# A change to a kernel

A Trainium2 kernel in raw Bass. Each change is traced through the code before it is run; then its result is given, and at the end why.

## The inputs

From the reference program:

~~~python
D_MODEL = 1024
BATCH = 1
SEQ = 1024
DEPTH = 1
DEC_BATCH = 8
DEC_SEQ = 16
PAST_LEN = 256
CHUNK = 64
EPS = 1e-6
SSM_HEADS = 32
SSM_HEADDIM = 64
D_INNER = SSM_HEADS * SSM_HEADDIM
D_STATE = 128
SSM_GROUPS = 8
HEADS_PER_GROUP = SSM_HEADS // SSM_GROUPS
CONV_W = 4
CONV_DIM = D_INNER + 2 * SSM_GROUPS * D_STATE
GROUP_NORM_DIM = D_INNER // SSM_GROUPS
N_HEADS = 16
N_KV = 4
HEAD_DIM = 64
Q_PER_KV = N_HEADS // N_KV
WINDOW = 128
WIN_CHUNKS = WINDOW // CHUNK
ATTN_DIM = N_HEADS * HEAD_DIM
KV_DIM = N_KV * HEAD_DIM
ATTN_SCALE = HEAD_DIM ** -0.5
PEER_HEADS = 8
N_KEYS = 128
N_EXPERTS = N_KEYS * N_KEYS
PEER_TOPK = 16
D_KEY = 256
D_HALF = D_KEY // 2
PEER_BLOCK = 256
OFF_XBC = D_INNER
OFF_DT = OFF_XBC + CONV_DIM
OFF_Q = OFF_DT + SSM_HEADS
OFF_K = OFF_Q + ATTN_DIM
OFF_V = OFF_K + KV_DIM
OFF_GATE = OFF_V + KV_DIM
IN_DIM = OFF_GATE + 2 * D_MODEL
kernel_name = "hybrid_ssd_swa_peer_stream_step"
~~~

The reference program's inputs, by name, type and shape:

~~~text
x_prompt: float32 [1, 1024, 1024]
x_sample: float32 [8, 16, 1024]
cache_attn_k: float32 [1, 8, 128, 4, 64]
cache_attn_v: float32 [1, 8, 128, 4, 64]
state_conv: float32 [1, 8, 3, 4096]
state_ssm: float32 [1, 8, 32, 64, 128]
c_prompt: float32 [1, 1024]
c_sample: float32 [8, 1024]
ada_w: float32 [1, 1024, 6144]
ada_b: float32 [1, 6144]
norm1_g: float32 [1, 1024]
w_in: float32 [1, 1024, 9760]
conv_w: float32 [1, 4, 4096]
conv_b: float32 [1, 4096]
dt_bias: float32 [1, 32]
a_log: float32 [1, 32]
d_skip: float32 [1, 32]
ssm_norm_g: float32 [1, 2048]
attn_sinks: float32 [1, 16]
w_branch_ssm: float32 [1, 2048, 1024]
w_branch_attn: float32 [1, 1024, 1024]
w_out: float32 [1, 1024, 1024]
norm2_g: float32 [1, 1024]
peer_wq: float32 [1, 1024, 2048]
peer_keys: float32 [1, 8, 2, 128, 128]
peer_u: float32 [1, 16384, 1024]
peer_v: float32 [1, 16384, 1024]
final_g: float32 [1024]
~~~

## The kernel

This version passes the check below. Parts that the changes do not touch are left out, as marked.

~~~python
import concourse.bass as bass
from concourse import mybir
from contextlib import ExitStack
P = 128
D = 1024
KD = D // P
SEQ = 1024
NB, TS = 8, 16
T = SEQ + NB * TS
NT = T // P
HALF = P // 2
NC_ = 1 + NB
EPS = 1e-6
COLS = ((0, 512), (512, 512), (1024, 128))
TB = 1536
CW = T // 3
DT = 5
ST = NT - DT
TD = DT * P
HW = TD // 2
TG_ = T - TD
H, HD, N = 32, 64, 128
G, R = 8, 4
INNER, CONV = H * HD, H * HD + 2 * G * N
TAPS = 4
NKV, QH, DH = 4, 4, 64
ATTN, KV = NKV * QH * DH, NKV * DH
PAST, CHUNK, N_KEYS = 128, 64, 128
PH, TOPK = 8, 16
HK = PH * TOPK
MZ, MG, MQ, MK, MX = INNER // P, 2 * D // P, ATTN // P, KV // P, CONV // P
TZ, TG, TQ = 0, MZ, MZ + MG
TK = TQ + MQ
NPLAIN = TK + MK
# ... lines 35 to 41 left out
ds = bass.ds
START = 1
C_ID, C_ONE, C_TRI, C_STRI, C_NEG, C_AM, C_IOTA, C_BM = 0, 128, 256, 512, 768, 1024, 1280, 1408
# ... lines 45 to 47 left out
    def __init__(self, eng, sem, per_turn=0, turn=0, before=0):
        self.eng, self.sem, self.per_turn, self.turn = eng, sem, per_turn, turn
        self.before = self.n = before
# ... lines 51 to 60 left out
def open_(nc, ctx):
# ... lines 62 to 67 left out
    def sb(name, shape, dt=F32):
        return ctx.enter_context(nc.sbuf_tensor(name, shape, dt))
    def pb(name, shape):
        return ctx.enter_context(nc.psum_tensor(name, shape, F32))
    def sem(name, n=None, at=START):
        got = [nc.alloc_semaphore(name if n is None else f"{name}{i}") for i in range(n or 1)]
        held.extend(got)
        for s in got:
            if at:
                nc.gpsimd.sem_inc(s, at)
        return got[0] if n is None else got
# ... lines 79 to 82 left out
def phase_modulation(nc, io, per):
    M = 2 * KD
    MB = 4
    with ExitStack() as ctx:
        sb, pb, sem = open_(nc, ctx)
        c = sb("cond", [P, KD, NC_])
        cs, bias, g1 = per["cond"], per["ada_b"], per["norm_g"]
        w = sb("ada_ring", [P, 2, MB, KD, P])
        raw = sb("mod_raw", [P, M, NC_])
        ps = pb("mod_psum", [P, 2, 512])
        consts_in, small_in, c_silu = sem("mod_consts_in"), sem("mod_small_in"), sem("mod_c_silu")
        w_in, mm, copied = sem("mod_w_in", 2), sem("mod_mm", 2), sem("mod_copied", 2)
# ... lines 95 to 136 left out
    for which, at in ((0, KD), (1, 4 * KD)):
# ... lines 138 to 181 left out
def phase_norm1(nc, io, per, hi, lo):
    with ExitStack() as ctx:
        sb, pb, sem = open_(nc, ctx)
        x = sb("n1_x", [P, KD, T])
        sq, tmp, rstd, out = sb("n1_sq", [P, 2, T]), sb("n1_tmp", [P, 2, T]), sb("n1_rstd", [P, T]), sb("n1_out", [P, 2, T])
        ps = pb("n1_ps", [P, TB])
        x_in = sem("n1_x_in")
# ... lines 189 to 203 left out
SPLIT = ((0, 0), (0, 1), (1, 0))
def product3(nc, ps, w, x, kt):
    for k in range(kt):
        for a, b in SPLIT:
            for c in range(3):
                last = nc.tensor.matmul(ps[:, c, 0:CW], w[a][:, k], x[b][:, k, c * CW:(c + 1) * CW],
                                        start=(k == 0 and (a, b) == SPLIT[0]), stop=(k == kt - 1 and (a, b) == SPLIT[-1]))
# ... lines 211 to 218 stand in the diff
        sb, pb, sem = open_(nc, ctx)
        w = sb("pr_w", [P, 2, KD, P])
        w2 = [sb("pr_w_" + n, [P, 2, KD, P], F32R) for n in ("hi", "lo")]
        wvd2 = [sb("pr_wvd_" + n, [P, KD, KV + H], F32R) for n in ("hi", "lo")]
        o = sb("pr_out", [P, 2, T])
        raw = sb("pr_raw", [P, 2, PADP + NB * PADS])
# ... lines 225 to 234 left out
        wm, mod_raw = sb("pr_wmod", [P, 2, KD, P]), sb("pr_mod_raw", [P, MODS, NC_])
        wm_in, mod_mm, mod_r, mod_added = sem("pr_wmod_in", 2), sem("pr_mod_mm", 2), sem("pr_mod_r", 2), sem("pr_mod_added")
        pm = pv[:, :, KV + H:KV + H + NC_]
        small_in, wvd_in = sem("pr_small_in"), sem("pr_wvd_in")
        w_hi, w_lo, wvd_hi, wvd_lo = sem("pr_w_hi", 2), sem("pr_w_lo", 2), sem("pr_wvd_hi"), sem("pr_wvd_lo")
        w_in, mm = sem("pr_w_in", 2), sem("pr_mm", 2)
        evac, stored = sem("pr_evac", 2), sem("pr_stored", 2)
# ... lines 242 to 246 left out
        @block.sync
        def _(sp):
# ... lines 249 to 265 stand in the diff
            sp.dma_start(io["v_sample"][:], vd[:, NT - 1, 0:KV]).then_inc(vstored, 16)
            for s in range(2):
                sp.wait_ge(tail_done[s], XT + START)
# ... lines 269 to 273 left out
        def _(pe):
            pe.wait_ge(wvd_lo, 1 + START)
            for t in range(NT):
                if t >= 2:
                    pe.wait_ge(vcopied, t - 1 + START)
                for k in range(KD):
                    for a, b in SPLIT:
                        last = nc.tensor.matmul(pv[:, t % 2, 0:KV + H], h[a][:, k, t * P:(t + 1) * P], wvd2[b][:, k],
                                                start=(k == 0 and (a, b) == SPLIT[0]), stop=(k == KD - 1 and (a, b) == SPLIT[-1]))
                last.then_inc(vmm, 1)
            def tile(i, s):
                pe.wait_ge(w_lo[s], i + 1 + START)
# ... lines 286 to 300 stand in the diff
            act.wait_ge(w_in[s], i * 16 + 16 + START)
            act.wait_ge(mm[s], i + START)
            nc.scalar.copy(w2[0][:, s], w[:, s]).then_inc(w_hi[s], 1)
        def rest_of_weights(dve, i, s):
            dve.wait_ge(w_hi[s], i + 1 + START)
            nc.vector.tensor_tensor(w2[1][:, s], w[:, s], w2[0][:, s].bitcast(F32), ALU.subtract).then_inc(w_lo[s], 1)
        @block.scalar
        def _(act):
            act.wait_ge(wvd_in, 16 + START)
# ... lines 310 to 316 stand in the diff
                        act.wait_ge(mm[s], i + 1 + START)
                        act.wait_ge(stored[s], i * 16 + START)
# ... lines 319 to 325 stand in the diff
                nc.scalar.copy(cut(raw[:, s, TAPS - 1:TAPS - 1 + 2 * CW]), ps[:, s, 0:2, 0:CW])
                nc.scalar.copy(raw[:, s, TAPS - 1 + 2 * CW:PADP], ps[:, s, 2, 0:SEQ - 2 * CW])
                nc.scalar.copy(raw[:, s, PADP:].rearrange("p (b t) -> p b t", t=PADS)[:, :, TAPS - 1:],
                               ps[:, s, 2, SEQ - 2 * CW:CW].rearrange("p (b t) -> p b t", t=TS)).then_inc(evac[s], 1)
                if more:
                    round_weights(act, i + (turns + 1), s)
            def give_xbc(i, s):
                act.wait_ge(conv_ready[s], i + 1 + START)
                act.wait_ge(stored[s], (i + turns) * 16 + START)
                nc.scalar.activation(o[:, s], acc2[:, s], ACT.Silu).then_inc(silu_done[s], 1)
                act.wait_ge(silu_done[s], i + 1 + START)
                act.dma_start(scr["xbc"][ds(i * 2 + s, 1)].rearrange("m p t -> p (m t)"), o[:, s]).then_inc(stored[s], 16)
# ... lines 338 to 349 left out
            for s in range(2):
                act.wait_ge(stored[s], (turns + XT) * 16 + START)
        @block.vector
        def _(dve):
            dve.wait_ge(wvd_hi, 1 + START)
            nc.vector.tensor_tensor(wvd2[1][:], wvd[:], wvd2[0][:].bitcast(F32), ALU.subtract).then_inc(wvd_lo, 1)
            for s in range(2):
                rest_of_weights(dve, 0, s)
            for t in range(NT):
                dve.wait_ge(vmm, t + 1 + START)
# ... lines 360 to 371 stand in the diff
                dve.wait_ge(mod_r[s], MODS // 2 + START)
            finish_modulation(nc, dve, per, mod_raw, MOD, MOD + MODS, mod_added)
            def convolve(i, more):
                ch = Steps(dve, chains, 12, i, before=1)
                for s in range(2):
                    if more:
                        rest_of_weights(dve, i + (turns + 1), s)
                    rp, rs = raw[:, s, 0:PADP], raw[:, s, PADP:].rearrange("p (b t) -> p b t", t=PADS)
                    dve.wait_ge(evac[s], i + turns + 1 + START)
# ... lines 381 to 404 left out
def phase_decay(nc, io, per, scr, vec):
    NP8 = NT - 1
    with ExitStack() as ctx:
        sb, pb, sem = open_(nc, ctx)
# ... lines 409 to 415 left out
        tri = [per["const"][:, C_TRI + n * P:C_TRI + (n + 1) * P] for n in range(2)]
# ... lines 417 to 440 left out
        def _(act):
            act.wait_ge(loaded, 32 + START)
            nc.scalar.activation(rate[:], rows[:, 1], ACT.Exp).then_inc(exped, 1)
            act.wait_ge(chain, 3 + START)
            nc.scalar.activation(t2[:], t1[:], ACT.Exp).then_inc(exped, 1)
# ... lines 446 to 448 left out
            nc.scalar.activation(toend[:], ps[:, 1, 0:NT * H].rearrange("p (t h) -> p t h", t=NT), ACT.Exp).then_inc(ended, 1)
        @block.tensor
        def _(pe):
            pe.wait_ge(chain, 6 + START)
            for b, (m, x) in enumerate(((tri, na), (stri, a))):
# ... lines 454 to 485 stand in the diff
        xdt_r, bk_r, seg_r, ea_r, dec_r, mt_r, cts_r = (sem("sd_" + n, 2) for n in ("xdtr", "bkr", "segr", "ear", "decr", "mtr", "ctsr"))
        y_r, s_r, y_read, h_done = (sem("sd_" + n, 2) for n in ("yr", "sr", "yread", "hdone"))
        xeb_r, sb_r, sb_done = (sem("sd_" + n, 2) for n in ("xebr", "sbr", "sbdone"))
        sq_r, var_r, root_r = (sem("sd_" + n) for n in ("sqr", "varr", "rootr"))
        y_out, y_st, hs_st, hp_st = sem("sd_yout", 2), sem("sd_yst", 2), sem("sd_hsst"), sem("sd_hpst")
        yg_r = sem("sd_yg")
# ... lines 492 to 494 left out
        tri = [per["const"][:, C_TRI + n * P:C_TRI + (n + 1) * P] for n in range(2)]
# ... lines 496 to 499 left out
        def previous(i, s, c):
            k = s * NT + c - 1
            return k % 2, i * (CH // 2) + k // 2 + 1
        SEMS_OF = (NB // 2, NB // 2 - 1)
        def sample_states_done(eng, i, s):
            q, u, _, _ = chunk(s, LAST)
            for e in range(2):
# ... lines 507 to 512 stand in the diff
            with eng.Fori(1, G // 2) as i:
                group(i, 0, (i - 1, 1))
                group(i, 1, (i, 0))
        @block.sync
        def _(sp):
            sp.dma_start(skip[:], io["d_skip"][:]).then_inc(small, 16)
            sp.dma_start(gain[:], io["ssm_g"][:]).then_inc(small, 16)
            with sp.Fori(0, G // 2) as i:
                for s in range(2):
                    g = i * 2 + s
                    sp.wait_ge(y_out[s], i + START)
# ... lines 524 to 534 stand in the diff
            def prepare(i, s, c):
# ... lines 536 to 542 stand in the diff
                pe.wait_ge(mt_r[q], u + START)
                for j in range(2):
# ... lines 545 to 555 stand in the diff
                pe.wait_ge(mt_r[q], u + 1 + START)
                pe.wait_ge(xdt_r[q], u + 1 + START)
                pe.wait_ge(cts_r[q], u + 1 + START)
                pe.wait_ge(y_read[q], u + START)
                pe.wait_ge(h_done[q], u + START)
                if c == LAST:
                    pe.wait_ge(h_in, i * 32 + (s + 1) * 16 + START)
                elif c > 0:
                    pq, n = previous(i, s, c)
                    pe.wait_ge(h_done[pq], n + START)
                for r in range(R):
# ... lines 567 to 573 left out
                    last = mm(o, xdt[:, q, r * HD:(r + 1) * HD], mt[:, q, r], start=(c == 0), stop=True, skip_group_check=(c == LAST))
                last.then_inc(y_r[q], 1)
                pe.wait_ge(bk_r[q], u + 1 + START)
                if c < LAST:
                    mm(psY[:, q, 256:512], bk[:, q], xe[:, q], start=True, stop=True).then_inc(s_r[q], 1)
                    return
                for b in range(NB):
# ... lines 581 to 598 stand in the diff
            def group(i, s, before):
                prepare(i, s, 0)
# ... lines 601 to 624 stand in the diff
                    act.wait_ge(tr[q], u + 1 + START)
                    act.wait_ge(s_r[q], u + START)
                    act.wait_ge(xdt_r[q], u + 1 + START)
                    nc.scalar.copy(bk[:, q], psT[:, q, 2 * P:3 * P]).then_inc(bk_r[q], 1)
                    act.wait_ge(cum[q], u + 1 + START)
# ... lines 630 to 653 stand in the diff
            act.wait_ge(hp_st, G * 16 + START)
        @block.gpsimd
        def _(pool):
            with pool.Fori(0, G // 2) as i:
                for s in range(2):
                    for c in range(NT):
                        q, u, ms, at = chunk(s, c)
                        u = i * (CH // 2) + u
# ... lines 662 to 668 stand in the diff
            v = nc.vector
            PER = 2 * (2 + (LAST - 1) + NB + 1)
# ... lines 671 to 689 stand in the diff
                    u = i * (CH // 2) + u
                    scaled = lambda out, kind: v.tensor_tensor(
# ... lines 692 to 698 stand in the diff
                    scaled(xdt, 2)
                    scaled(xe, 3).then_inc(xdt_r[q], 1)
                def masked(c):
                    q, u, ms, at = chunk(s, c)
# ... lines 703 to 705 left out
                    dve.wait_ge(y_r[q], u + START)
                    v.tensor_tensor(mt[:, q], dec[:, q], psT[:, q, 3 * P:4 * P].unsqueeze(1).to_broadcast([P, R, P]), ALU.mult).then_inc(mt_r[q], 1)
                def after(c):
                    q, u, ms, at = chunk(s, c)
                    u = i * (CH // 2) + u
                    dve.wait_ge(y_r[q], u + 1 + START)
# ... lines 712 to 720 left out
                    elif c < LAST:
                        hv = hp[:].rearrange("p (r d) -> p r d", d=HD)
                        pq, n = previous(i, s, c)
                        dve.wait_ge(h_done[pq], n + START)
                        ch.link(v.tensor_tensor(hv, hv, ea[:, q, :, P - 1:P].to_broadcast([P, R, HD]), ALU.mult))
                        v.tensor_tensor(hp[:], hp[:], psY[:, q, 256:512], ALU.add).then_inc(h_done[q], 1)
                    else:
                        dve.wait_ge(xdt_r[q], u + 1 + START)
                        dve.wait_ge(h_in, g * 16 + 16 + START)
                        def rows_of(b):
                            e, n = b % 2, b // 2
                            dve.wait_ge(sb_r[e], g * SEMS_OF[e] + n + START)
                            v.tensor_scalar(xeb[:, e], xe[:, q], per["const"][:, C_BM + b:C_BM + b + 1], None, ALU.mult).then_inc(xeb_r[e], 1)
                        def update(b):
                            e, n = b % 2, b // 2
                            hv = h0[:, b].rearrange("p (r d) -> p r d", d=HD)
                            ch.link(v.tensor_tensor(hv, hv, ea[:, q, :, b * TS + TS - 1:(b + 1) * TS].to_broadcast([P, R, HD]), ALU.mult))
                            if b < NB - 1:
                                dve.wait_ge(sb_r[e], g * SEMS_OF[e] + n + 1 + START)
                            else:
                                dve.wait_ge(s_r[q], u + 1 + START)
                            v.tensor_tensor(h0[:, b], h0[:, b], psR[:, e, 0:W], ALU.add).then_inc(h_done[q] if b == NB - 1 else sb_done[e], 1)
                        rows_of(0)
                        for b in range(NB):
                            if b < NB - 1:
                                rows_of(b + 1)
                            update(b)
                before(0)
                masked(0)
                for c in range(NT):
                    if c < LAST:
                        before(c + 1)
                    after(c)
                    if last and c == 3:
# ... lines 755 to 763 stand in the diff
            ch.close()
            with dve.Fori(1, G // 2) as i:
                ch = Steps(dve, chain, PER, i, before=-1)
# ... lines 767 to 770 left out
def phase_attention(nc, io, per, scr):
    SCALE = DH ** -0.5
    LAST = NT - 1
    K2 = 2 * P
    with ExitStack() as ctx:
        sb, pb, sem = open_(nc, ctx)
# ... lines 777 to 821 left out
        def _(pe):
            mm = nc.tensor.matmul
            def scores(i, s, c):
# ... lines 825 to 829 left out
                if c < LAST:
                    lo = P if c == 0 else 0
                    for r in range(QH):
                        last = mm(psS[:, q, r, lo:K2], qT[:, s, r, c * P:(c + 1) * P], kT[:, s, (c - 1) * P + lo:(c + 1) * P], start=True, stop=True)
                else:
                    pe.wait_ge(qs_r[s], i + 1 + START)
                    for b in range(NB):
                        at = slice(SEQ + b * TS, SEQ + (b + 1) * TS)
# ... lines 838 to 974 left out
def phase_split_product(nc, io, per, name, src, weights, kt, extras, scale, dst):
    with ExitStack() as ctx:
        sb, pb, sem = open_(nc, ctx)
        x = [sb(f"{name}_x_{n}", [P, kt, T], F32R) for n in ("hi", "lo")]
        w = [sb(f"{name}_w_{n}", [P, 2, kt, P], F32R) for n in ("hi", "lo")]
        w_new = sb(f"{name}_w_new", [P, kt, P])
        ex = sb(f"{name}_extras", [P, len(extras), T])
        out = sb(f"{name}_out", [P, 2, T])
        g1 = sb(f"{name}_gate", [P, 2, NC_])
        ps = pb(f"{name}_ps", [P, 2, 3, 512])
# ... lines 985 to 990 stand in the diff
        block = begin(nc, ctx)
        @block.sync
        def _(sp):
            def load_weights(i, s):
                sp.wait_ge(w_lo[1 - s], i + s + START)
                sp.dma_start(w_new[:], weights[ds(i * 2 + s, 1)].rearrange("m p k c -> p (m k) c")).then_inc(w_in[s], 16)
            def load_extras(i, s):
                sp.wait_ge(done[1 - s], i + s + START)
                for n, tile in enumerate(extras):
                    sp.dma_start(ex[:, n], tile(i * 2 + s)).then_inc(ex_in[s], 16)
            load_weights(0, 0)
            for k in range(kt):
                if k >= 2:
                    sp.wait_ge(x_lo, k - 1 + START)
                sp.dma_start(out[:, k % 2], src[k]).then_inc(x_in[k % 2], 16)
# ... lines 1006 to 1013 left out
        def _(act):
            def high_weights(i, s):
# ... lines 1016 to 1021 stand in the diff
            high_weights(0, 0)
            for k in range(kt):
                act.wait_ge(x_in[k % 2], k // 2 * 16 + 16 + START)
                nc.scalar.copy(x[0][:, k], out[:, k % 2]).then_inc(x_hi, 1)
# ... lines 1026 to 1034 stand in the diff
        @block.tensor
        def _(pe):
            for k in range(kt):
# ... lines 1038 to 1054 left out
        def _(dve):
            v = nc.vector
            def low_weights(i, s):
                dve.wait_ge(w_hi[s], i + 1 + START)
                v.tensor_tensor(w[1][:, s], w_new[:], w[0][:, s].bitcast(F32), ALU.subtract).then_inc(w_lo[s], 1)
            def finish(i, s):
                m = i * 2 + s
                if scale == "modulation":
                    v.tensor_copy(g1[:, s], per["mod"][:, ds(m + 2 * KD, 1)].rearrange("p m c -> p (m c)")).then_inc(gate_r[s], 1)
# ... lines 1064 to 1069 stand in the diff
                    v.tensor_scalar(out[:, s, 2 * CW:SEQ], ps[:, s, 2, 0:SEQ - 2 * CW], g1[:, s, 0:1], None, ALU.mult)
                    v.tensor_tensor(samples(out[:, s]), ps[:, s, 2, SEQ - 2 * CW:CW].rearrange("p (b t) -> p b t", t=TS),
                                    g1[:, s, 1:NC_].unsqueeze(2).to_broadcast([P, NB, TS]), ALU.mult).then_inc(scaled[s], 1)
                else:
                    v.tensor_tensor(cut(out[:, s]), banks(ps[:, s]), cut(ex[:, 0]), ALU.mult).then_inc(scaled[s], 1)
                if adds:
                    dve.wait_ge(scaled[s], i + 1 + START)
                    v.tensor_tensor(out[:, s], out[:, s], ex[:, len(extras) - 1], ALU.add).then_inc(done[s], 1)
            low_weights(0, 0)
            for k in range(kt):
                dve.wait_ge(x_hi, k + 1 + START)
                v.tensor_tensor(x[1][:, k], out[:, k % 2], x[0][:, k].bitcast(F32), ALU.subtract).then_inc(x_lo, 1)
# ... lines 1082 to 1088 left out
def phase_merge(nc, io, per, scr):
    tile_of = lambda array, first: lambda m: array[ds(m + first, 1)].rearrange("m p t -> p (m t)")
    phase_split_product(nc, io, per, "ms", scr["ynorm"], io["w_ssm"], INNER // P, [tile_of(scr["plain"], TG)], "gate", scr["branch"])
# ... lines 1092 to 1095 left out
def phase_peer(nc, io, per, scr):
    with ExitStack() as ctx:
        per = dict(per, late=ctx.enter_context(nc.sbuf_tensor("late_const", [P, L_N], F32)))
        hd = [ctx.enter_context(nc.sbuf_tensor("hd_" + n, [P, KD, TD], F32R)) for n in ("hi", "lo")]
        rows = ctx.enter_context(nc.sbuf_tensor("h_rows", [P, ST, D], F32))
        at = ctx.enter_context(nc.sbuf_tensor("picked_at", [P, ST, HK], U32))
# ... lines 1102 to 1110 left out
def phase_norm2(nc, io, per, scr, hd, hg, rows):
    with ExitStack() as ctx:
        sb, pb, sem = open_(nc, ctx)
        x = sb("n2_x", [P, KD, T])
        sq, tmp, rstd, out = sb("n2_sq", [P, 2, T]), sb("n2_tmp", [P, 2, T]), sb("n2_rstd", [P, T]), sb("n2_out", [P, 2, T])
        ps, pst = pb("n2_ps", [P, TB]), pb("n2_pst", [P, 2, ST, P])
        late_in, x_in, squared, summed, rooted, chain, made, turned, kept = (
# ... lines 1118 to 1195 left out
        sb, pb, sem = open_(nc, ctx)
# ... lines 1197 to 1212 left out
        k_in, w_hi, w_lo, mm, q_r, sc_mm, sc_r, done = (sem("pk_" + n, HALVES) for n in ("kin", "whi", "wlo", "mm", "qr", "scmm", "scr", "done"))
        chain, e_in, e_out, out_r, w_in = (sem("pk_" + n) for n in ("chain", "ein", "eout", "outr", "win"))
# ... lines 1215 to 1219 left out
        def tile_of(n, s, k):
            return (n * 2 + s) * TURNS + k, k % RING, (n * 2 + s) * (TURNS // RING) + k // RING
# ... lines 1222 to 1435 left out
    S = 4
    US, UP = NBAT // S, NBAT // 2
    with ExitStack() as ctx:
        sb, pb, sem = open_(nc, ctx)
# ... lines 1440 to 1443 left out
        cur_r, stored, ev = sem("gt_cur_r", 2), sem("gt_stored", 2), sem("gt_ev", 2)
        hot_r, weighed, weighed_too, mm = (sem("gt_" + n, S) for n in ("hot", "weighed", "weighed_too", "mm"))
# ... lines 1446 to 1517 left out
def phase_experts(nc, io, per, scr, hd, rows, at, share):
# ... lines 1519 to 1526 left out
    GE = GB * E
    with ExitStack() as ctx:
        sb, pb, sem = open_(nc, ctx)
# ... lines 1530 to 1820 left out
def finish_output(nc, io, per, scr, acc, acc_g):
    LP = SEQ - TD
    with ExitStack() as ctx:
        sb, pb, sem = open_(nc, ctx)
        x = sb("fo_x", [P, KD, T])
        fg = sb("fo_g", [P, KD])
        sq, rstd, y = sb("fo_sq", [P, 2, T]), sb("fo_rstd", [P, T]), sb("fo_y", [P, 2, T])
        late = sb("fo_late", [P, 2, P])
        ps, pst = pb("fo_ps", [P, TB]), pb("fo_pst", [P, 2, ST * P])
        x_in, x_r, y_st, y_r = sem("fo_xin"), sem("fo_xr"), sem("fo_yst", 2), sem("fo_yr")
# ... lines 1831 to 1890 left out
def build(nc, io, outs):
    io = dict(io, **outs)
    with ExitStack() as ctx:
        sb, pb, sem = open_(nc, ctx)
        dram = lambda name, shape: nc.dram_tensor(name, shape, F32, kind="Internal").ap()
        scr = {
            "plain": dram("scr_plain", [NPLAIN, P, T]), "xbc": dram("scr_xbc", [MX, P, T]),
            "vd": dram("scr_vd", [P, NT, KV + H]), "ynorm": dram("scr_ynorm", [INNER // P, P, T]),
            "attn": dram("scr_attn", [ATTN // P, P, T]), "merged": dram("scr_merged", [KD, P, T]), "branch": dram("scr_branch", [KD, P, T]),
            "x1": dram("scr_x1", [KD, P, T]), "gate": dram("scr_gate", [P, TD // HALF, N_KEYS, HALF]), "u_rows": dram("scr_u_rows", [N_KEYS * P, D]),
        }
        per = {"mod": sb("mod", [P, 6 * KD, NC_]),
               "gain": sb("gain", [P, 2, KD, NC_]), "eps": sb("eps", [P, 1]),
               "cond": sb("cond_silu", [P, KD, NC_]), "ada_b": sb("ada_bias", [P, 6 * KD]), "norm_g": sb("norm_gains", [P, 2, KD])}
        nc.vector.memset(per["eps"][:], EPS)
        with nc.sbuf_tensor("const", [P, C_N], F32) as const:
            front = dict(per, const=const)
            phase_modulation(nc, io, front)
# ... lines 1909 to 1915 stand in the diff
        phase_peer(nc, io, per, scr)
def kernel(**inputs):
# ... lines 1918 to 1941 left out
    w_in = a["w_in"][0]
# ... lines 1943 to 1951 left out
        "ada_w": tiles(a["ada_w"][0]), "ada_b": col(a["ada_b"][0], 6 * KD),
        "norm_g": np.stack([col(a["norm1_g"][0], KD), col(a["norm2_g"][0], KD)], 1),
        "final_g": col(a["final_g"], KD),
        "w_main": tiles(np.concatenate([cols(0, INNER), cols(off_g, 2 * D), cols(off_q, ATTN), cols(off_k, KV), cols(off_xbc, CONV)], 1)),
# ... lines 1956 to 1978 left out
    feed, io = {}, {}
    for name, v in arrays.items():
        feed["in_" + name] = np.ascontiguousarray(v)
        io[name] = nc.dram_tensor("in_" + name, feed["in_" + name].shape, F32, kind="ExternalInput").ap()
# ... lines 1983 to 1998 left out
~~~

## The check

Each version is built for the chip and then run in the instruction-level simulator with its race detector on. The run must end, and the outputs must be finite and agree with the reference within bounds. A version can fail by a data race, a semaphore race, a deadlock, NaN or inf, wrong values, a read of memory that it has not written, or a refusal by the build. The simulator fills memory that was never written with NaN and refuses most reads of bytes that still belong to an earlier tile.

## Change 1, to the kernel above

~~~diff
--- before.py
+++ after.py
@@ -211,8 +211,9 @@
     return last
 def phase_projection(nc, io, per, h, scr):
     MOD, MODS = 2 * KD, 4 * KD
-    runs = ((TZ, MZ, ACT.Silu), (TG, MG, ACT.Sigmoid), (TQ, MQ + MK, ACT.Copy))
-    turns = NPLAIN // 2
+    runs = ((0, MZ, ACT.Silu, 0), (MZ, MQ + MK, ACT.Copy, MG))
+    turns = (MZ + MQ + MK) // 2
+    ZT = MZ // 2
     XT = MX // 2
     PADP, PADS = TAPS - 1 + SEQ, TAPS - 1 + TS
     with ExitStack() as ctx:
@@ -249,17 +250,18 @@
             sp.dma_start(wvd[:], io["w_vdt"][:]).then_inc(wvd_in, 16)
             sp.dma_start(hist[:], io["conv_hist"][:]).then_inc(small_in, 16)
             sp.dma_start(cw[:], io["conv_w"][:]).then_inc(small_in, 16)
-            def load(i, s):
+            def load(i, s, skipped):
                 sp.wait_ge(w_lo[s], i + START)
-                sp.dma_start(w[:, s], io["w_main"][ds(i * 2 + s, 1)].rearrange("m p k c -> p (m k) c")).then_inc(w_in[s], 16)
-            with sp.Fori(0, MODS // 2) as i:
+                sp.dma_start(w[:, s], io["w_main"][ds(i * 2 + s + skipped, 1)].rearrange("m p k c -> p (m k) c")).then_inc(w_in[s], 16)
+            with sp.Fori(0, ZT) as i:
                 for s in range(2):
-                    load(i, s)
-                    sp.wait_ge(mod_mm[s], i + START)
-                    sp.dma_start(wm[:, s], io["ada_w"][ds(i * 2 + s + MOD, 1)].rearrange("m p k c -> p (m k) c")).then_inc(wm_in[s], 16)
-            with sp.Fori(MODS // 2, turns + XT) as i:
+                    load(i, s, 0)
+                    for r in range(2):
+                        sp.wait_ge(mod_mm[r], i * 2 + s + START)
+                        sp.dma_start(wm[:, r], io["ada_w"][ds(i * 4 + (s * 2 + r + MOD), 1)].rearrange("m p k c -> p (m k) c")).then_inc(wm_in[r], 16)
+            with sp.Fori(ZT, turns + XT) as i:
                 for s in range(2):
-                    load(i, s)
+                    load(i, s, MG)
             sp.wait_ge(vcopied, NT + START)
             sp.dma_start(scr["vd"][:], vd[:]).then_inc(vstored, 16)
             sp.dma_start(io["v_prompt"][:], vd[:, NT - 2, 0:KV]).then_inc(vstored, 16)
@@ -286,15 +288,16 @@
                 pe.wait_ge(evac[s], i + START)
                 product3(nc, ps[:, s], [x[:, s] for x in w2], h, KD).then_inc(mm[s], 1)
             pe.wait_ge(vcopied, NT + START)
-            with pe.Fori(0, MODS // 2) as i:
+            with pe.Fori(0, ZT) as i:
                 for s in range(2):
                     tile(i, s)
-                    pe.wait_ge(wm_in[s], i * 16 + 16 + START)
-                    pe.wait_ge(mod_r[s], i + START)
-                    for k in range(KD):
-                        last = nc.tensor.matmul(pm[:, s], wm[:, s, k], per["cond"][:, k], start=(k == 0), stop=(k == KD - 1))
-                    last.then_inc(mod_mm[s], 1)
-            with pe.Fori(MODS // 2, turns + XT) as i:
+                    for r in range(2):
+                        pe.wait_ge(wm_in[r], (i * 2 + s) * 16 + 16 + START)
+                        pe.wait_ge(mod_r[r], i * 2 + s + START)
+                        for k in range(KD):
+                            last = nc.tensor.matmul(pm[:, r], wm[:, r, k], per["cond"][:, k], start=(k == 0), stop=(k == KD - 1))
+                        last.then_inc(mod_mm[r], 1)
+            with pe.Fori(ZT, turns + XT) as i:
                 for s in range(2):
                     tile(i, s)
         def round_weights(act, i, s):
@@ -310,7 +313,7 @@
             nc.scalar.copy(wvd2[0][:], wvd[:]).then_inc(wvd_hi, 1)
             for s in range(2):
                 round_weights(act, 0, s)
-            for first, count, func in runs:
+            for first, count, func, skipped in runs:
                 f = first // 2
                 with act.Fori(f, f + count // 2) as i:
                     for s in range(2):
@@ -319,7 +322,7 @@
                         nc.scalar.activation(cut(o[:, s]), banks(ps[:, s]), func).then_inc(evac[s], 1)
                         round_weights(act, i + 1, s)
                         act.wait_ge(evac[s], i + 1 + START)
-                        act.dma_start(scr["plain"][ds(i * 2 + s, 1)].rearrange("m p t -> p (m t)"), o[:, s]).then_inc(stored[s], 16)
+                        act.dma_start(scr["plain"][ds(i * 2 + s + skipped, 1)].rearrange("m p t -> p (m t)"), o[:, s]).then_inc(stored[s], 16)
             def take_raw(i, s, more):
                 act.wait_ge(mm[s], i + turns + 1 + START)
                 act.wait_ge(tail_done[s], i + START)
@@ -360,12 +363,13 @@
                 nc.vector.tensor_copy(vd[:, t], pv[:, t % 2, 0:KV + H]).then_inc(vcopied, 1)
             Steps(dve, chains).step(nc.vector.memset(raw[:, :, 0:TAPS - 1], 0.0))
             dve.wait_ge(small_in, 32 + START)
-            with dve.Fori(1, MODS // 2 + 1) as i:
+            with dve.Fori(1, ZT + 1) as i:
                 for s in range(2):
                     rest_of_weights(dve, i, s)
-                    dve.wait_ge(mod_mm[s], i + START)
-                    nc.vector.tensor_copy(mod_raw[:, ds(i * 2 + (s - 2), 1)].rearrange("p m c -> p (m c)"), pm[:, s]).then_inc(mod_r[s], 1)
-            with dve.Fori(MODS // 2 + 1, turns + 1) as i:
+                    for r in range(2):
+                        dve.wait_ge(mod_mm[r], i * 2 + (s - 1) + START)
+                        nc.vector.tensor_copy(mod_raw[:, ds(i * 4 + (s * 2 + r - 4), 1)].rearrange("p m c -> p (m c)"), pm[:, r]).then_inc(mod_r[r], 1)
+            with dve.Fori(ZT + 1, turns + 1) as i:
                 for s in range(2):
                     rest_of_weights(dve, i, s)
             for s in range(2):
@@ -454,32 +458,43 @@
                 nc.tensor.matmul(ps[:, b, 0:NP8 * H], m[0], x[:, 0:NP8].rearrange("p t h -> p (t h)"), start=True, stop=True)
                 last = nc.tensor.matmul(ps[:, b, NP8 * H:NT * H], m[1], x[:, NP8], start=True, stop=True)
             last.then_inc(summed, 1)
-def phase_ssd(nc, io, per, scr):
+def phase_ssd(nc, io, per, scr, h):
     with ExitStack() as ctx0:
         vec = ctx0.enter_context(nc.sbuf_tensor("decay_vec", [P, G, 4, NT, R], F32))
         phase_decay(nc, io, per, scr, vec)
-        ssd_groups(nc, io, per, scr, vec)
-def ssd_groups(nc, io, per, scr, vec):
+        ssd_groups(nc, io, per, scr, vec, h)
+def ssd_groups(nc, io, per, scr, vec, h):
     LAST = NT - 1
     CH = 18
     W = R * HD
+    NV = len(COLS)
+    FP = KD * len(SPLIT)
+    PIECES = T // CW
+    F = FP * PIECES
     with ExitStack() as ctx:
         sb, pb, sem = open_(nc, ctx)
-        xT, bT, cT, zT = sb("sd_xT", [P, 2, 2, T]), sb("sd_bT", [P, 2, T]), sb("sd_cT", [P, 2, T]), sb("sd_zT", [P, 2, 2, T])
+        xT, bT, cT, zT = sb("sd_xT", [P, 2, 2, T]), sb("sd_bT", [P, 2, T]), sb("sd_cT", [P, 2, T]), sb("sd_zT", [P, 2, T])
         h0 = sb("sd_h0", [P, NB, W])
         hp = sb("sd_h", [P, W])
         vg = sb("sd_vec", [P, 2, 4, NT, R])
         skip, gain = sb("sd_skip", [P, G, 2]), sb("sd_gain", [P, G, 2])
         sg = sb("sd_skip_gain", [P, 2, 2, 2])
-        y, sq, rs = sb("sd_y", [P, 2, 2, T]), sb("sd_sq", [P, 2, T]), sb("sd_rs", [P, T])
+        y, rs = sb("sd_y", [P, 2, 2, T]), sb("sd_rs", [P, T])
+        sq = zT
         xdt, xe, bk = sb("sd_xdt", [P, 2, W]), sb("sd_xe", [P, 2, W]), sb("sd_bk", [P, 2, N])
-        seg, dec, ea, mt, cts = (sb("sd_" + n, [P, 2, R, P]) for n in ("seg", "dec", "ea", "mt", "cts"))
+        seg, ea, cts = (sb("sd_" + n, [P, 2, R, P]) for n in ("seg", "ea", "cts"))
+        dec = mt = seg
         xeb = sb("sd_xeb", [P, 2, W])
         psT = pb("sd_psT", [P, 2, 512])
-        psA = pb("sd_psA", [P, 2, 512])
+        psA = pb("sd_psA", [P, 512])
         psY = pb("sd_psY", [P, 2, 512])
         psR = pb("sd_psR", [P, 2, 512])
-        x_in, h_in = sem("sd_in", 2), sem("sd_h_in")
+        psF = pb("sd_psF", [P, 512])
+        fw, fw2 = sb("sd_gate_w", [P, KD, P]), [sb("sd_gate_w_" + n, [P, 2, KD, P], F32R) for n in ("hi", "lo")]
+        fo = sb("sd_gate_out", [P, 2, CW])
+        fw_in, fw_hi, fw_lo = sem("sd_fw_in"), sem("sd_fw_hi", 2), sem("sd_fw_lo", 2)
+        f_mm, f_out, f_st = sem("sd_f_mm"), sem("sd_f_out"), sem("sd_f_st", 2)
+        x_in, z_in, h_in = sem("sd_in", 2), sem("sd_z_in"), sem("sd_h_in")
         small = sem("sd_small")
         vg_ready = sem("sd_vg", 2)
         tr, cum = sem("sd_tr", 2), sem("sd_cum", 2)
@@ -507,6 +522,12 @@
                 eng.wait_ge(sb_done[e], (i * 2 + s + 1) * SEMS_OF[e] + START)
             eng.wait_ge(h_done[q], i * (CH // 2) + u + 1 + START)
         FINAL = (G // 2 - 1, 1)
+        VARIANCES = {0: (0, 2), 2: (2, NV)}
+        ROOTS = {2: (0, NV)}
+        TAKEN = {4: 0, 7: 1}
+        IN_CHUNK = 8
+        IN_CHUNKS = IN_CHUNK * (LAST - 2)
+        IN_ROWS = (2 * F - IN_CHUNKS) // NB
         def over_groups(eng, group):
             group(0, 0, None)
             group(0, 1, (0, 0))
@@ -524,11 +545,17 @@
                     tile_of = lambda src, m: src[ds(m, 1)].rearrange("m p t -> p (m t)")
                     for j in range(2):
                         sp.dma_start(xT[:, s, j], tile_of(scr["xbc"], g * 2 + j)).then_inc(x_in[s], 16)
-                        sp.dma_start(zT[:, s, j], tile_of(scr["plain"], g * 2 + (TZ + j))).then_inc(x_in[s], 16)
                     sp.dma_start(bT[:, s], tile_of(scr["xbc"], g + INNER // P)).then_inc(x_in[s], 16)
                     sp.dma_start(cT[:, s], tile_of(scr["xbc"], g + (INNER // P + G))).then_inc(x_in[s], 16)
+                    sp.wait_ge(fw_lo[1], g + START)
+                    sp.dma_start(fw[:], io["w_main"][ds(g * 2 + TG, 1)].rearrange("m p k c -> p (m k) c")).then_inc(fw_in, 16)
                     sp.wait_ge(hs_st, g * 16 + START)
                     sp.dma_start(h0[:], io["ssm_in"][ds(g, 1)].rearrange("g n b w -> n (g b) w")).then_inc(h_in, 16)
+                    sp.wait_ge(fw_lo[0], g + 1 + START)
+                    sp.dma_start(fw[:], io["w_main"][ds(g * 2 + (TG + 1), 1)].rearrange("m p k c -> p (m k) c")).then_inc(fw_in, 16)
+                    sp.wait_ge(var_r, g * NV + START)
+                    for j in range(2):
+                        sp.dma_start(zT[:, j], tile_of(scr["plain"], g * 2 + (TZ + j))).then_inc(z_in, 16)
         @block.tensor
         def _(pe):
             mm = nc.tensor.matmul
@@ -536,7 +563,7 @@
                 q, u, ms, at = chunk(s, c)
                 u = i * (CH // 2) + u
                 if c == 0:
-                    pe.wait_ge(x_in[s], i * 96 + 96 + START)
+                    pe.wait_ge(x_in[s], i * 64 + 64 + START)
                     pe.wait_ge(vg_ready[s], i + 1 + START)
                 pe.wait_ge(xdt_r[q], u + START)
                 pe.wait_ge(bk_r[q], u + START)
@@ -545,11 +572,25 @@
                     nc.tensor.transpose(psT[:, q, j * P:(j + 1) * P], xT[:, s, j, at], ident)
                 nc.tensor.transpose(psT[:, q, 2 * P:3 * P], bT[:, s, at], ident)
                 mm(psT[:, q, 3 * P:4 * P], bT[:, s, at], cT[:, s, at], start=True, stop=True).then_inc(tr[q], 1)
-                pe.wait_ge(seg_r[q], u + START)
-                pe.wait_ge(ea_r[q], u + START)
+                pq, n = previous(i, s, c)
+                pe.wait_ge(seg_r[pq], n + START)
+                pe.wait_ge(ea_r[pq], n + START)
                 for r in range(R):
-                    last = mm(psA[:, q, r * P:(r + 1) * P], vg[:, s, 0, c, r:r + 1].to_broadcast([P, P]), tri[ms], start=True, stop=True)
+                    last = mm(psA[:, r * P:(r + 1) * P], vg[:, s, 0, c, r:r + 1].to_broadcast([P, P]), tri[ms], start=True, stop=True)
                 last.then_inc(cum[q], 1)
+            def gates(i, s, first, end):
+                g = i * 2 + s
+                for f in range(first, end):
+                    n, p = f // FP, f % FP
+                    j, k, (a, b) = n // PIECES, p // len(SPLIT), SPLIT[p % len(SPLIT)]
+                    at = slice(n % PIECES * CW, (n % PIECES + 1) * CW)
+                    if f % F == 0:
+                        pe.wait_ge(fw_lo[j], g + 1 + START)
+                    if p == 0:
+                        pe.wait_ge(f_out, g * 2 * PIECES + n + START)
+                    last = mm(psF[:, 0:CW], fw2[a][:, j, k], h[b][:, k, at], start=(p == 0), stop=(p == FP - 1))
+                    if p == FP - 1:
+                        last.then_inc(f_mm, 1)
             def scan(i, s, c):
                 q, u, ms, at = chunk(s, c)
                 u = i * (CH // 2) + u
@@ -581,18 +622,19 @@
                     e, n = b % 2, b // 2
                     pe.wait_ge(xeb_r[e], i * NB + s * (NB // 2) + n + 1 + START)
                     if n == 0:
-                        pe.wait_ge(root_r, i * 6 + s * 3 + START)
+                        pe.wait_ge(root_r, (i * 2 + s) * NV + START)
                     pe.wait_ge(sb_done[e], (i * 2 + s) * SEMS_OF[e] + n + START)
                     last = mm(psR[:, e, 0:W], bk[:, q], xeb[:, e], start=True, stop=True)
                     last.then_inc(s_r[q] if b == NB - 1 else sb_r[e], 1)
+                    gates(i, s, IN_CHUNKS + b * IN_ROWS, IN_CHUNKS + (b + 1) * IN_ROWS if b < NB - 1 else 2 * F)
             def variances(i, s, first, end):
                 if first == 0:
                     pe.wait_ge(sq_r, i * 2 + s + 1 + START)
                     sample_states_done(pe, i, s)
                 for n in range(first, end):
                     a, w = COLS[n]
-                    if n == 2:
-                        pe.wait_ge(root_r, i * 6 + s * 3 + 1 + START)
+                    if n >= 2:
+                        pe.wait_ge(root_r, (i * 2 + s) * NV + n - 1 + START)
                     for j in range(2):
                         last = mm(psR[:, n % 2, 0:w], ones, sq[:, j, a:a + w], start=(j == 0), stop=(j == 1))
                     last.then_inc(var_r, 1)
@@ -601,24 +643,41 @@
                 for c in range(NT):
                     if c < LAST:
                         prepare(i, s, c + 1)
+                        if 0 < c < LAST - 1:
+                            gates(i, s, (c - 1) * IN_CHUNK, c * IN_CHUNK)
                     scan(i, s, c)
-                    if before and c == 0:
-                        variances(*before, 0, 2)
-                    if before and c == 2:
-                        variances(*before, 2, 3)
+                    if before and c in VARIANCES:
+                        variances(*before, *VARIANCES[c])
             over_groups(pe, group)
-            variances(*FINAL, 0, 3)
+            variances(*FINAL, 0, NV)
         @block.scalar
         def _(act):
-            def roots(i, s):
-                act.wait_ge(y_out[1 - s], i + s + START)
-                for n, (a, w) in enumerate(COLS):
-                    act.wait_ge(var_r, i * 6 + s * 3 + n + 1 + START)
+            def roots(i, s, first, end):
+                if first == 0:
+                    act.wait_ge(y_out[1 - s], i + s + START)
+                for n in range(first, end):
+                    a, w = COLS[n]
+                    act.wait_ge(var_r, (i * 2 + s) * NV + n + 1 + START)
                     nc.scalar.activation(rs[:, a:a + w], psR[:, n % 2, 0:w], ACT.Sqrt, bias=per["eps"][:, 0:1], scale=1.0 / W).then_inc(root_r, 1)
+            def round_gate_weights(i, s, j, first):
+                g = i * 2 + s
+                act.wait_ge(fw_in, g * 32 + j * 16 + 16 + START)
+                if not first:
+                    act.wait_ge(f_mm, g * 2 * PIECES - (1 - j) * PIECES + START)
+                nc.scalar.copy(fw2[0][:, j], fw[:]).then_inc(fw_hi[j], 1)
+            def take_gates(i, s, n):
+                g, b = i * 2 + s, n % 2
+                act.wait_ge(f_mm, g * 2 * PIECES + n + 1 + START)
+                act.wait_ge(f_st[b], (g * PIECES + n // 2) * 16 + START)
+                nc.scalar.copy(fo[:, b], psF[:, 0:CW]).then_inc(f_out, 1)
+                act.wait_ge(f_out, g * 2 * PIECES + n + 1 + START)
+                m, at = n // PIECES, slice(n % PIECES * CW, (n % PIECES + 1) * CW)
+                act.dma_start(scr["plain"][ds(g * 2 + (TG + m), 1), :, at].rearrange("m p t -> p (m t)"), fo[:, b]).then_inc(f_st[b], 16)
             def store_y(i, s):
                 act.wait_ge(y_out[s], i + 1 + START)
                 act.dma_start(scr["ynorm"][ds((i * 2 + s) * 2, 2)].rearrange("m p t -> p m t"), y[:, s]).then_inc(y_st[s], 16)
             def group(i, s, before):
+                round_gate_weights(i, s, 0, before is None)
                 for c in range(NT):
                     q, u, ms, at = chunk(s, c)
                     u = i * (CH // 2) + u
@@ -630,24 +689,31 @@
                     act.wait_ge(cts_r[q], u + START)
                     act.wait_ge(h_done[q], u + START)
                     act.wait_ge(seg_r[q], u + 1 + START)
-                    nc.scalar.activation(ea[:, q].rearrange("p r l -> p (r l)"), psA[:, q], ACT.Exp).then_inc(ea_r[q], 1)
+                    nc.scalar.activation(ea[:, q].rearrange("p r l -> p (r l)"), psA[:], ACT.Exp).then_inc(ea_r[q], 1)
                     act.wait_ge(mt_r[q], u + START)
                     for r in range(R):
                         last = nc.scalar.activation(dec[:, q, r], seg[:, q, r], ACT.Exp, bias=vg[:, s, 1, c, r:r + 1])
                     last.then_inc(dec_r[q], 1)
-                    if before and c == 2:
-                        roots(*before)
+                    if c == 2:
+                        round_gate_weights(i, s, 1, before is None)
+                    if before and c in ROOTS:
+                        roots(*before, *ROOTS[c])
+                    if c in TAKEN:
+                        take_gates(i, s, TAKEN[c])
                     if before and c == 5:
                         store_y(*before)
+                for n in range(len(TAKEN), 2 * PIECES):
+                    take_gates(i, s, n)
                 act.wait_ge(yg_r, i * 2 + s + 1 + START)
-                act.wait_ge(var_r, i * 6 + s * 3 + START)
                 nc.scalar.activation(sq[:], y[:, s], ACT.Square).then_inc(sq_r, 1)
                 sample_states_done(act, i, s)
                 act.dma_start(io["ssm_sample"][ds(i * 2 + s, 1)].rearrange("g n b w -> n (g b) w"), h0[:]).then_inc(hs_st, 16)
                 act.dma_start(io["ssm_prompt"][ds(i * 2 + s, 1)].rearrange("g n w -> n (g w)"), hp[:]).then_inc(hp_st, 16)
             over_groups(act, group)
-            roots(*FINAL)
+            roots(*FINAL, 0, NV)
             store_y(*FINAL)
+            for b in range(2):
+                act.wait_ge(f_st[b], G * PIECES * 16 + START)
             for s in range(2):
                 act.wait_ge(y_st[s], G // 2 * 16 + START)
             act.wait_ge(hs_st, G * 16 + START)
@@ -662,7 +728,7 @@
                         pool.wait_ge(ea_r[q], u + 1 + START)
                         pool.wait_ge(y_r[q], u + START)
                         if c == 0:
-                            pool.wait_ge(x_in[s], i * 96 + 96 + START)
+                            pool.wait_ge(x_in[s], i * 64 + 64 + START)
                         nc.gpsimd.tensor_tensor(cts[:, q], cT[:, s, at].unsqueeze(1).to_broadcast([P, R, P]), ea[:, q], ALU.mult).then_inc(cts_r[q], 1)
         @block.vector
         def _(dve):
@@ -671,19 +737,22 @@
             dve.wait_ge(small, 32 + START)
             def normalize(ch, i, s):
                 g = i * 2 + s
-                dve.wait_ge(root_r, g * 3 + 3 + START)
+                dve.wait_ge(root_r, g * NV + NV + START)
                 ch.link(v.reciprocal(rs[:], rs[:]))
                 dve.wait_ge(yg_r, g + 1 + START)
                 for j in range(2):
                     ins = v.scalar_tensor_tensor(out=y[:, s, j], in0=y[:, s, j], scalar=sg[:, s, 1, j:j + 1], in1=rs[:], op0=ALU.mult, op1=ALU.mult)
                 ins.then_inc(y_out[s], 1)
+            def rest_of_gate_weights(g, j):
+                dve.wait_ge(fw_hi[j], g + 1 + START)
+                v.tensor_tensor(fw2[1][:, j], fw[:], fw2[0][:, j].bitcast(F32), ALU.subtract).then_inc(fw_lo[j], 1)
             def group(ch, i, s, last):
                 g = i * 2 + s
                 v.tensor_copy(vg[:, s].rearrange("p k t r -> p (k t r)"), vec[:, ds(g, 1)].rearrange("p g k t r -> p (g k t r)")).then_inc(vg_ready[s], 1)
                 ch.link(v.tensor_copy(sg[:, s, 0], skip[:, ds(g, 1)].rearrange("p g j -> p (g j)")))
                 ch.link(v.tensor_copy(sg[:, s, 1], gain[:, ds(g, 1)].rearrange("p g j -> p (g j)")))
                 dve.wait_ge(vg_ready[s], i + 1 + START)
-                dve.wait_ge(x_in[s], i * 96 + 96 + START)
+                dve.wait_ge(x_in[s], i * 64 + 64 + START)
                 dve.wait_ge(y_st[s], i * 16 + START)
                 def before(c):
                     q, u, ms, at = chunk(s, c)
@@ -692,7 +761,8 @@
                         out[:, q].rearrange("p (r d) -> p r d", d=HD), psT[:, q, 0:W].rearrange("p (r d) -> p r d", d=HD),
                         vg[:, s, kind, c].unsqueeze(2).to_broadcast([P, R, HD]), ALU.mult)
                     dve.wait_ge(cum[q], u + 1 + START)
-                    v.tensor_tensor(seg[:, q], psA[:, q].rearrange("p (r l) -> p r l", r=R),
+                    dve.wait_ge(y_r[q], u + START)
+                    v.tensor_tensor(seg[:, q], psA[:].rearrange("p (r l) -> p r l", r=R),
                                     neg[ms].unsqueeze(1).to_broadcast([P, R, P]), ALU.add).then_inc(seg_r[q], 1)
                     dve.wait_ge(tr[q], u + 1 + START)
                     dve.wait_ge(s_r[q], u + START)
@@ -755,9 +825,14 @@
                         normalize(ch, *last)
                     if c < LAST:
                         masked(c + 1)
+                    if c == 0:
+                        rest_of_gate_weights(g, 0)
+                    if c == 4:
+                        rest_of_gate_weights(g, 1)
                 q, u, _, _ = chunk(s, LAST)
                 dve.wait_ge(y_read[q], i * (CH // 2) + u + 1 + START)
-                v.tensor_tensor(y[:, s], y[:, s], zT[:, s], ALU.mult).then_inc(yg_r, 1)
+                dve.wait_ge(z_in, g * 32 + 32 + START)
+                v.tensor_tensor(y[:, s], y[:, s], zT[:], ALU.mult).then_inc(yg_r, 1)
             ch = Steps(dve, chain, PER - 1, 0)
             group(ch, 0, 0, None)
             group(ch, 0, 1, (0, 0))
@@ -985,6 +1060,7 @@
         x_in, x_hi, x_lo = sem(f"{name}_x_in", 2), sem(f"{name}_x_hi"), sem(f"{name}_x_lo")
         w_in, w_hi, w_lo, mm, ex_in, scaled, done, stored, gate_r = (
             sem(f"{name}_{n}", 2) for n in ("w_in", "w_hi", "w_lo", "mm", "ex_in", "scaled", "done", "stored", "gate_r"))
+        opened = sem(f"{name}_opened", 2)
         adds = scale == "modulation" or len(extras) > 1
         if not adds:
             done = scaled
@@ -1016,6 +1092,10 @@
                 act.wait_ge(w_in[s], i * 16 + 16 + START)
                 act.wait_ge(mm[s], i + START)
                 nc.scalar.copy(w[0][:, s], w_new[:]).then_inc(w_hi[s], 1)
+            def open_gate(i, s):
+                if scale == "gate":
+                    act.wait_ge(ex_in[s], (i + 1) * 16 * len(extras) + START)
+                    nc.scalar.activation(ex[:, 0], ex[:, 0], ACT.Sigmoid).then_inc(opened[s], 1)
             def store(i, s):
                 act.wait_ge(done[s], i + 1 + START)
                 act.dma_start(dst[ds(i * 2 + s, 1)].rearrange("m p t -> p (m t)"), out[:, s]).then_inc(stored[s], 16)
@@ -1026,9 +1106,11 @@
             high_weights(0, 1)
             with act.Fori(0, KD // 2 - 1) as i:
                 for s in range(2):
+                    open_gate(i, s)
                     high_weights(i + 1, s)
                     store(i, s)
             for s in range(2):
+                open_gate(KD // 2 - 1, s)
                 store(KD // 2 - 1, s)
             for s in range(2):
                 act.wait_ge(stored[s], KD // 2 * 16 + START)
@@ -1064,6 +1146,8 @@
                     dve.wait_ge(gate_r[s], i + 1 + START)
                 dve.wait_ge(stored[s], i * 16 + START)
                 dve.wait_ge(ex_in[s], (i + 1) * 16 * len(extras) + START)
+                if scale == "gate":
+                    dve.wait_ge(opened[s], i + 1 + START)
                 dve.wait_ge(mm[s], i + 1 + START)
                 if scale == "modulation":
                     v.tensor_scalar(cut(out[:, s, 0:2 * CW]), ps[:, s, 0:2, 0:CW], g1[:, s, 0:1], None, ALU.mult)
@@ -1909,7 +1993,7 @@
             with nc.sbuf_tensor("h_hi", [P, KD, T], F32R) as hi, nc.sbuf_tensor("h_lo", [P, KD, T], F32R) as lo:
                 phase_norm1(nc, io, front, hi, lo)
                 phase_projection(nc, io, front, (hi, lo), scr)
-            phase_ssd(nc, io, front, scr)
+                phase_ssd(nc, io, front, scr, (hi, lo))
             phase_attention(nc, io, front, scr)
             phase_merge(nc, io, front, scr)
             phase_out(nc, io, front, scr)
~~~

### Trace

1. Hunks in order.
- Projection drops the MG gate tiles: `runs`, `turns`, `ZT`, shifted indices into `w_main` and `scr["plain"]`.
- Modulation does two tiles per projection tile: `wm[:, r]`, `pm[:, r]`, `wm_in`, `mod_mm`, `mod_r`.
- `phase_ssd` takes `h`. `zT` is halved, `sq = zT`, `dec = mt = seg`, `psA` shrinks to one bank, and `psF`, `fw`, `fw2`, `fo` and seven semaphore names are new.
- The SP loads, PE `prepare`, `gates` and `variances`, the ACT rounding, taking and roots, the pool count, and the DVE waits change.
- The split product gains `open_gate` and `opened`.
- `build` runs the SSD inside the scope of `h_hi` and `h_lo`.

2. Projection indices. MZ=16, MG=16, MQ=8, MK=2, so `turns`=13 and ZT=8. Run one covers i=0..7, tiles 0..15. Run two covers i=8..12 with skip 16, tiles 32..41, and TQ=32. XBC weights start at i=13: 26+16=42=NPLAIN. The last is i=28, s=1: 57+16=73 of 74 tiles. The indices agree.

3. Modulation counts. The load index `i * 4 + (s * 2 + r + MOD)` runs 16..47, which is 32 tiles. DVE trip i=1, s=0 waits `mod_mm[r]` for 1 and writes column r. Trip i=8, s=1 waits for 16 and writes 30+r. The final wait `MODS // 2` is 16, equal to 8*2 increments per r.

4. Can that ring lock? SP issues `load(0,0)`, two wm loads, `load(0,1)`, then waits `mod_mm[0]` for 1. PE gets there after `tile(0,0)`, which needs only initial rounding. PE's mods at (0,1) need `mod_r`=1, so DVE must pass `rest_of_weights(1,0)`, hence `load(1,0)`. SP reaches that load after waiting `mod_mm`≥1 only. At the end, (7,1) needs `mod_r`≥15 from DVE i=8, s=0, hence `load(8,0)`. SP's last wait before it is `mod_mm`≥15, met by (7,0). No cycle. The `pm` slots follow pv's slot dimension, and each r waits for its own read.

5. Space. h pair 73728; const about 5664; per 2852; vec 4608: 86852. xT 18432, bT 9216, cT 9216, zT 9216: 132932. h0, hp, vg, skip, gain, sg add 10528: 143460. y and rs add 23040: 166500. xdt, xe, bk add 5120: 171620. seg, ea, cts add 12288: 183908. xeb 2048: 185956. fw 4096, fw2 16384, fo 3072: 209508. The Trainium skill's SBUF page gives about 208 KiB usable. About 3,300 bytes remain. Lines 492 to 494 are left out and could hold a small tensor. PSUM: 2+1+2+2+1=8 banks, exactly full.

6. Single `psA`. `prepare` waits `seg_r[pq]` and `ea_r[pq]` at `previous`. For c=0, s=0, k=-1 gives slot 1, count i*9, which is the last chunk of the group before. For c=1, s=0, k=0 gives slot 0, count i*9+1. Both readers are finished before the write. ACT reads after `seg_r[q]` u+1, so DVE and ACT do not meet in the bank.

7. Does `dec = mt = seg` lose data? DVE writes seg for chunk c, where chunk c-2 had mt in that slot. The new `dve.wait_ge(y_r[q], u + START)` closes the PE read. ACT's Exp is elementwise in place after `seg_r`. DVE's multiply is in place, and ACT's exp must be finished first. Its `dec_r` wait would be in left-out lines 703 to 705. `scan` waits `mt_r` u+1. Could the new wait block? `before(c+1)` wants y of chunk c-1, which `after(c-1)` already awaited.

8. `sq = zT`. SP loads z of group g after `var_r` ≥ 3g, when PE has read the last sq. DVE multiplies after `z_in` ≥ 32g+32, two DMAs of 16. ACT squares after `yg_r` ≥ g+1. The removed `var_r` wait is implied by z load, z_in and yg_r. Next, PE reads after `sq_r`. The chain is closed both ways.

9. `x_in`: xT twice, bT, cT make 64 per turn. PE, pool and DVE all ask for 64i+64.

10. Gate pieces: FP=24, F=72, 2F=144. Chunks 1..6 issue 0..48 in eights; rows issue 48+12b up to 144. Piece 0 ends in chunk 3, and ACT takes it at c=4. Piece 1 starts in PE chunk 4 and waits `f_out` ≥ 6g+1. ACT at c=4 needs chunk 4's `tr`, `xdt_r`, `cum`, `seg_r` and older counts, not `scan(4)`. Piece 1 ends in chunk 6 and is taken at c=7. Piece 2 begins at b=0 needing 6g+2, given. Piece 3 begins at b=2 needing 6g+3, which ACT gives after its chunk loop, waiting only on `f_mm` and `f_st`. The last piece ends at b=7. No cycle.

11. Gate weights. SP loads j=0 after `fw_lo[1]` ≥ g and j=1 after `fw_lo[0]` ≥ g+1, so the single `fw` is overwritten only after both readers. ACT rounds j=0 after `f_mm` ≥ 6g-3 and j=1 after 6g, so the old slot's matmuls are complete. DVE's low part follows `fw_hi`. For g=1: SP waits `fw_lo[1]`≥1 (DVE c=4 of group 0), `hs_st`≥16 (ACT end of group 0), `fw_lo[0]`≥2 (DVE c=0), `var_r`≥3 (PE chunk 2). ACT's c==2 rounding precedes `roots`, and its load depends on DVE c=0 only. Its wait needs nothing from PE's chunk 2. Operands are F32R on both sides, 384 columns, one bank.

12. `take_gates`: store counts per b are 3 per group, matching `g * PIECES + n // 2`. The DMA waits `f_out`, and the final waits are 24*16 per slot. The gate tiles have landed before the merge. Destination tiles g*2+TG+m run 16..31.

13. Variances and roots: NV=3. n=2 waits 3g+1, the root of bank 0. Roots at c=2 follow PE's variances(2,3), and `scan(2)` needs no later ACT work. `normalize` at DVE c==3 wants 3g+3.

14. `open_gate`: ACT waits for the full `ex_in[s]`, applies Sigmoid in place, and DVE waits `opened`. The reload of `ex` waits `done[1-s]`, after DVE's read. It precedes `high_weights(i+1, s)`, which waits `mm[s]` ≥ i+1; for that PE needs no extras of turn i. SP's order in lines 1006 to 1013 and the attention merge call are left out. With either natural order, extras(i,0) depends only on finish(i-1,1). The printed call uses "gate".

15. Weighing. No printed line produces a fault. The riskiest access is DVE's write of `seg[:, q]` over bytes PE reads as `mt`, closed by `dve.wait_ge(y_r[q], u + START)`. The remaining doubt is the margin of about 3,300 bytes and left-out lines. The forecast is a pass.

Verdict before the run: it passes the check (chance of passing: 86 in 100).

### Result

The version passed the check. It also gave the right result on a Trainium2 chip.

## Why change 1 passed

A near version failed with a data race:

~~~text
PsumBankConflict: PSUM bank conflict (core 0): DVE READ(sd_psR) and the earlier PE WRITE(sd_psR) both use PSUM bank 5, partitions 0-31, and nothing orders them: the earlier instruction is PE instruction #5055 and engine DVE is only synchronized with PE instructions through #5044.
Prior Instruction I-2400 :  PE Matmult wait:S[sd_sbdone1]>=1 out=[dt.float32@sd_psR_set+256:[[512, 128], [1, 256]]] in=[dt.float32@sd_xeb_set+256:[[512, 128], [1, 256]], dt.float32@sd_bk_set:[[256, 128], [1, 128]]] start_tensor_calc=True stop_tensor_calc=True tile_size=(128, 128) tile_position=(0, 0)  update:S[sd_sbr1]++1
[cut]
~~~

From that version to this one (the hunks that bear on the fault; 9 others are left out):

~~~diff
--- before.py
+++ after.py
@@ -490,10 +489,10 @@
         psA = pb("sd_psA", [P, 512])
         psY = pb("sd_psY", [P, 2, 512])
-        psR = pb("sd_psR", [P, 2, W])
-        psF = pb("sd_psF", [P, 2, 512])
+        psR = pb("sd_psR", [P, 2, 512])
+        psF = pb("sd_psF", [P, 512])
         fw, fw2 = sb("sd_gate_w", [P, KD, P]), [sb("sd_gate_w_" + n, [P, 2, KD, P], F32R) for n in ("hi", "lo")]
         fo = sb("sd_gate_out", [P, 2, CW])
         fw_in, fw_hi, fw_lo = sem("sd_fw_in"), sem("sd_fw_hi", 2), sem("sd_fw_lo", 2)
-        f_mm, f_out, f_st = sem("sd_f_mm", 2), sem("sd_f_out", 2), sem("sd_f_st", 2)
+        f_mm, f_out, f_st = sem("sd_f_mm"), sem("sd_f_out"), sem("sd_f_st", 2)
         x_in, z_in, h_in = sem("sd_in", 2), sem("sd_z_in"), sem("sd_h_in")
         small = sem("sd_small")
@@ -626,5 +625,5 @@
                         pe.wait_ge(root_r, (i * 2 + s) * NV + START)
                     pe.wait_ge(sb_done[e], (i * 2 + s) * SEMS_OF[e] + n + START)
-                    last = mm(psR[:, e], bk[:, q], xeb[:, e], start=True, stop=True)
+                    last = mm(psR[:, e, 0:W], bk[:, q], xeb[:, e], start=True, stop=True)
                     last.then_inc(s_r[q] if b == NB - 1 else sb_r[e], 1)
                     gates(i, s, IN_CHUNKS + b * IN_ROWS, IN_CHUNKS + (b + 1) * IN_ROWS if b < NB - 1 else 2 * F)
@@ -811,5 +810,5 @@
                             else:
                                 dve.wait_ge(s_r[q], u + 1 + START)
-                            v.tensor_tensor(h0[:, b], h0[:, b], psR[:, e], ALU.add).then_inc(h_done[q] if b == NB - 1 else sb_done[e], 1)
+                            v.tensor_tensor(h0[:, b], h0[:, b], psR[:, e, 0:W], ALU.add).then_inc(h_done[q] if b == NB - 1 else sb_done[e], 1)
                         rows_of(0)
                         for b in range(NB):
~~~

The easiest place to break is `psR`. In the sample chunk PE writes `psR[:, e, 0:W]` for row b+1 while DVE's `update(b)` reads the other `e`. The waits `sb_r[e]` and `sb_done[e]` are kept per slot, and they do not order PE's write of row b+1 against DVE's `update(b)`. The slots must therefore lie in different banks. `pb("sd_psR", [P, 2, 512])` does that: 512 fp32 are 2048 bytes, one bank per `e`.

The near version had `[P, 2, W]` with W = 256, so both slots filled one bank. Counting `psT` 0-1, `psA` 2, `psY` 3-4 puts `psR` in bank 5, the bank in the message. The PE write is at `sd_psR_set+256`, the slot e=1. Its wait `S[sd_sbdone1]>=1` is START + 0, so it is likely row b=1 of group 0. DVE was synchronized through #5044. The near version's `IN_ROWS` is not printed; row 0 at #5044, ten gate matmuls and row 1 at #5055 would fit the numbers, so the read is likely `update(0)`.

The rule is in the message and on the Trainium skill's PSUM page: two engines must not meet in one bank × quadrant, even in disjoint columns. The second `psR` bank was paid for by cutting `psF` to `[P, 512]`, which keeps the total at 8.

The trace in hindsight. The forecast was right, but the trace never tested the pair that broke nearby. Step 5 only counted "2+1+2+2+1=8 banks"; no step asked whether `psR`'s slots share a bank while PE writes one and DVE reads the other. Steps 6 to 13 closed the remaining reuse, among them `psA`, `seg`, `zT` and the gate counts. Step 11 has one false phrase, "its load depends on DVE c=0 only": on SP that load also stands behind `sp.wait_ge(hs_st, g * 16 + START)` and `fw_lo[1]`. For g=1 both are met by group 0, so no cycle follows. Step 13's "Roots at c=2 follow PE's variances(2,3)" holds only for the third root: `variances(2, 3)` itself waits for the first root, as the step's own 3g+1 says, and PE and ACT alternate there without a cycle. The 209508-byte sum recounts; it takes `const` as 5664 from `C_BM` plus 8, since `C_N` is not printed. The pass settles the space doubt and step 14's left-out SP order. Steps 4, 5, 7 and 14 leaned on left-out lines.

To carry over. When a change re-divides PSUM among double-buffered tiles, compute each slot's bytes against the 2 KiB bank: semaphores kept per slot protect only if two slots used by different engines at once lie in different banks or different quadrants.
